# A change to a kernel

A Trainium2 kernel in Tile for eight cores. Each change is traced through the code before it is run; then its result is given, and at the end why.

## The inputs

From the reference program:

~~~python
D_MODEL = 1024
BATCH = 1
SEQ = 512
DEPTH = 2
POOL_WINDOWS = (2, 4, 8, 16)
N_POOL_GROUPS = len(POOL_WINDOWS)
POOL_WIDTH = D_MODEL // 2
POOL_GROUP = POOL_WIDTH // N_POOL_GROUPS
RET_HEADS = 4
RET_QK_DIM = 64
RET_V_DIM = 128
RET_WIDTH = RET_HEADS * RET_V_DIM
RET_CHUNK = 128
ROPE_BASE = 10000.0
AB_SPLITS = (POOL_WIDTH,
             POOL_WIDTH + RET_HEADS * RET_QK_DIM,
             POOL_WIDTH + 2 * RET_HEADS * RET_QK_DIM,
             POOL_WIDTH + 2 * RET_HEADS * RET_QK_DIM + RET_WIDTH)
AB_IN = POOL_WIDTH + 2 * RET_HEADS * RET_QK_DIM + 2 * RET_WIDTH
AB_OUT_IN = POOL_WIDTH + RET_WIDTH
HGRN_HEADS = 8
HGRN_EXPAND = 128
HGRN_FDIM = HGRN_HEADS * HGRN_EXPAND
HGRN_V_DIM = D_MODEL // HGRN_HEADS
HGRN_CHUNK = 32
C_SPLITS = (HGRN_FDIM, 2 * HGRN_FDIM, 2 * HGRN_FDIM + D_MODEL)
C_IN = 2 * HGRN_FDIM + 2 * D_MODEL
PEER_HEADS = 8
PEER_NKEYS = 128
PEER_EXPERTS = PEER_NKEYS * PEER_NKEYS
PEER_KEY_DIM = 256
PEER_HALF = PEER_KEY_DIM // 2
def setup_float32(seed: int = 0) -> dict:
    key = jax.random.key(0)
    ks = jax.random.split(key, 16)
    def nrm(k, shape, scale):
        return jax.random.normal(k, shape, jnp.float32) * scale
    return {
        "x": nrm(ks[0], (BATCH, SEQ, D_MODEL), 1.0),
        "ab_w_in": nrm(ks[1], (N_EVEN, D_MODEL, AB_IN), D_MODEL ** -0.5),
        "pool_w": nrm(ks[2], (N_EVEN, N_POOL_GROUPS, POOL_GROUP, POOL_GROUP), POOL_GROUP ** -0.5),
        "pool_scale": 1.0 + nrm(ks[3], (N_EVEN, POOL_WIDTH), 0.02),
        "ret_norm_g": 1.0 + nrm(ks[4], (N_EVEN, RET_WIDTH), 0.02),
        "ab_w_out": nrm(ks[5], (N_EVEN, AB_OUT_IN, D_MODEL), AB_OUT_IN ** -0.5 * DN_BETA),
        "c_w_in": nrm(ks[6], (N_ODD, D_MODEL, C_IN), D_MODEL ** -0.5),
        "hgrn_lb": nrm(ks[7], (DEPTH, HGRN_FDIM), 0.1),
        "hgrn_norm_g": 1.0 + nrm(ks[8], (N_ODD, HGRN_HEADS * HGRN_V_DIM), 0.02),
        "c_w_out": nrm(ks[9], (N_ODD, D_MODEL, D_MODEL), D_MODEL ** -0.5 * DN_BETA),
        "peer_w_q": nrm(ks[10], (DEPTH, D_MODEL, PEER_HEADS * PEER_KEY_DIM), D_MODEL ** -0.5),
        "peer_sub_keys": nrm(ks[11], (DEPTH, PEER_HEADS, 2, PEER_NKEYS, PEER_HALF), PEER_HALF ** -0.5),
        "peer_u": nrm(ks[12], (DEPTH, PEER_EXPERTS, D_MODEL), D_MODEL ** -0.5),
        "peer_v": nrm(ks[13], (DEPTH, PEER_EXPERTS, D_MODEL), PEER_HEADS ** -0.5 * DN_BETA),
        "ln_g": 1.0 + nrm(ks[14], (DEPTH, 2, D_MODEL), 0.02),
        "ln_b": nrm(ks[15], (DEPTH, 2, D_MODEL), 0.02),
    }
def setup_float32(seed=0):
    import zlib
    import numpy as np
    out = dict(_drawn_inputs(seed))
    spreads = {}
    factors = {'pool_scale': 6.879, 'ret_norm_g': 8.0, 'hgrn_norm_g': 8.0}
    for name, (base, spread) in spreads.items():
        noise = np.random.default_rng([zlib.crc32(name.encode()), seed]).standard_normal(out[name].shape)
        drawn = base * np.exp(spread * noise) if base else spread * noise
        out[name] = jnp.asarray(drawn.astype(out[name].dtype))
    for name, factor in factors.items():
        out[name] = (out[name] * factor).astype(out[name].dtype)
    return out
def setup_inputs():
    return {k: jnp.asarray(v).astype(jnp.bfloat16) for k, v in setup_float32(0).items()}
~~~

## The kernel

This version passes the check below. Parts that the changes do not touch are left out, as marked.

~~~python
import math
import numpy as np
import ml_dtypes
import concourse.bass as bass
from concourse import mybir
BF = mybir.dt.bfloat16
F32 = mybir.dt.float32
I32 = mybir.dt.int32
ALU = mybir.AluOpType
ACT = mybir.ActivationFunctionType
AX = mybir.AxisListType
GROUPS = [list(range(8))]
ALPHA = 4 ** 0.25
EPS = 1e-5
# ... lines 15 to 21 stand in the diff
    return {"peer_u": (None, c, None), "peer_v": (None, c, None)}
def _tables():
    bf = ml_dtypes.bfloat16
    ident = np.eye(128, dtype=np.float32)
# ... lines 26 to 41 stand in the diff
        o += v.shape[1]
    cb = np.concatenate(list(parts.values()), 1).astype(bf)
# ... lines 44 to 49 stand in the diff
    inv = 1.0 / (10000.0 ** np.linspace(0.0, 1.0, 32))
    for c in range(8):
        h, half = c % 4, c // 4
        own = half * 256 + np.arange(256)
        pos = np.concatenate([own, (1 - half) * 256 + np.arange(256)])
        lg = math.log1p(-2.0 ** (-5 - h))
        for lo, n, fac in ((0, 512, np.exp(lg * (256.0 - pos)) / 8), (512, 256, np.exp(lg * (own - 256.0)))):
            p = pos[:n]
            ang = inv[:, None] * p[None, :]
            co, si = np.cos(ang) * fac, np.sin(ang) * fac
            rope[c, :, 0, lo:lo + n] = np.concatenate([co, co])
            rope[c, :, 1, lo:lo + n] = np.concatenate([-si, si])
        w = WINDOWS[h]
        d = own[None, :] - pos[:, None]
        m = (d >= 0).astype(np.float32)
# ... lines 65 to 78 stand in the diff
        nc.sync.dma_start(out=out, in_=in_)
    import contextlib
    with contextlib.ExitStack() as st:
        cst = st.enter_context(tc.sbuf_pool(name="cst", bufs=1))
        tabs = st.enter_context(tc.sbuf_pool(name="tabs", bufs=1))
        ar = st.enter_context(tc.sbuf_pool(name="ar", bufs=1))
        ust = st.enter_context(tc.sbuf_pool(name="ust", bufs=2))
        big = st.enter_context(tc.sbuf_pool(name="big", bufs=1))
        wk = st.enter_context(tc.sbuf_pool(name="wk", bufs=1))
        oh = st.enter_context(tc.sbuf_pool(name="oh", bufs=2))
        ps = st.enter_context(tc.psum_pool(name="ps", bufs=4))
        pg = st.enter_context(tc.psum_pool(name="pg", bufs=2))
        pt = st.enter_context(tc.psum_pool(name="pt", bufs=2))
        def mm(shape=None, name="mm"):
            return ps.tile(shape or [128, 512], F32, name=name, tag="mm")
        cb = cst.tile(list(cb_np.shape), BF, name="cb")
        dma(cb[:, 0:128], cb_d[:, 0:128])
        C = {k: cb[:, o:o + n] for k, (o, n) in offs.items()}
# ... lines 97 to 101 left out
        wqk = ar.tile([128, 8, 128], BF, name="wqk", offset=OFF["wqk"])
        wvug = ar.tile([128, 8, 384], BF, name="wvug", offset=OFF["wvug"])
        dma(wqk[:, :, 64:128], w_in[:, :, bass.ds(head * 64 + 768, 64)])
        dma(wqk[:, :, 0:64], w_in[:, :, bass.ds(head * 64 + 512, 64)])
        dma(wvug[:, :, 0:128], w_in[:, :, bass.ds(head * 128 + 1024, 128)])
        dma(wvug[:, :, 128:256], w_in[:, :, bass.ds(head * 128, 128)])
        rope = ar.tile([64, 2, 768], F32, name="rope", offset=OFF["rope"])
        dma(rope[:], rope_d[bass.ds(pid, 1)].rearrange("c p a t -> p (c a) t"))
        dma(wvug[:, :, 256:384], w_in[:, :, bass.ds(head * 128 + 1536, 128)])
        cpm = ar.tile([128, 4, 2, 256], BF, name="cpm", offset=OFF["cpm"])
        dma(cpm[:].rearrange("p a b t -> p (a b t)"), cp_d[bass.ds(pid, 1)].rearrange("c p j w t -> p (c j w t)"))
        rows = wk.tile([72, 128], BF, name="rows", tag="rows")
        dma(rows[0:32, :], ins["ln_g"].rearrange("l j (k p) -> (l j k) p", p=128))
        dma(rows[32:64, :], ins["ln_b"].rearrange("l j (k p) -> (l j k) p", p=128))
        dma(rows[64:65, :], ins["pool_scale"][:, bass.ds(head * 128, 128)])
        dma(rows[65:66, :], ins["ret_norm_g"][:, bass.ds(head * 128, 128)])
        dma(rows[66:67, :], ins["hgrn_norm_g"][:, bass.ds(pid * 128, 128)])
        dma(rows[67:69, :], ins["hgrn_lb"][:, bass.ds(pid * 128, 128)])
        poolw = wk.tile([128, 128], BF, name="poolw", tag="poolw")
        dma(poolw[:], ins["pool_w"][0, bass.ds(head, 1)].rearrange("g c d -> c (g d)"))
# ... lines 122 to 142 stand in the diff
            if flip[0]:
                nc.scalar.copy(out=out, in_=in_)
            else:
                nc.vector.tensor_copy(out=out, in_=in_)
        def transpose8(dst, src_of):
            tp = pt.tile([128, 8, 128], BF, name="tp", tag="tp")
            for k in range(8):
# ... lines 150 to 178 stand in the diff
                kw = dict(repeat=repeat) if repeat else dict(rearrange=rearrange)
                inc = cc.remote_dma_broadcast_einops(out, in_, remote_sem=cc.sems[0], **kw)
                cc.wait_inc(cc.sems[0], inc, acquire=[out])
        def rstd_of(mean, sq, n, name):
            st_ = ar.tile([128, 2, n], F32, name=name + "_st", offset=OFF["st256"]) if n == 256 else wk.tile([128, 2, n], F32, name=name + "_st", tag=name + "_st")
            nc.scalar.activation(st_[:, 0], mean, ACT.Square)
            nc.vector.tensor_tensor(out=st_[:, 1], in0=sq, in1=st_[:, 0], op=ALU.subtract)
            nc.vector.tensor_scalar(out=st_[:, 1], in0=st_[:, 1], scalar1=0.0, scalar2=None, op0=ALU.max)
# ... lines 187 to 192 stand in the diff
            nc.scalar.activation(rs[:, :, 1, :], r, ACT.Square)
            sp = pg.tile([128, 2, 32], F32, name="ln_ps", tag="pg")
# ... lines 195 to 201 stand in the diff
            h = wk.tile([128, 8, 32], BF, name="ln_h", tag=f"ln_h{z}")
            gc, bc_ = [cols[:, o + li * 8:o + li * 8 + 8].unsqueeze(2).to_broadcast([128, 8, 32]) for o in (0, 32)]
            nc.vector.tensor_tensor(out=zt[:], in0=zt[:], in1=gc, op=ALU.mult)
            nc.vector.tensor_tensor(out=h[:], in0=zt[:], in1=bc_, op=ALU.add)
            if gather is not None:
                exchange(gather[:, z].rearrange("p r k t -> p r (k t)"), h[:].rearrange("p k t -> p (k t)"), repeat="R p f -> S p R f")
            res = None
            if need_res:
                res = wk.tile([128, 8, 32], F32, name="res", tag=f"res{z}")
                nc.gpsimd.tensor_tensor(out=res[:], in0=zt[:], in1=bc_, op=ALU.add)
            return h, res
        def layer_norms(r_of, li, need_res=True, gather=True):
            hall = big.tile([128, 2, 8, 8, 32], BF, name="hall", tag="hall") if gather else None
            hr = [layer_norm(r_of(z), li, z, need_res, hall) for z in range(2)]
            return [a for a, _ in hr], [b for _, b in hr], hall
        def mix_out(y_of, wout, res):
            o = mm([128, 8, 64], "mix_ps")
            for m in range(8):
                for k in range(8):
                    nc.tensor.matmul(o[:, m, :], lhsT=wout[:, k, m * 128:(m + 1) * 128], rhs=y_of(k), start=k == 0, stop=k == 7)
            def r_of(z):
                r = wk.tile([128, 8, 32], F32, name="mix_r", tag=f"mix_r{z}")
# ... lines 224 to 262 stand in the diff
                    out=cand[:, :, o:o + na * nb].rearrange("p t (a b) -> p t a b", b=nb),
                    in0=vt16[:, :, 0, a0:a0 + na].unsqueeze(3).to_broadcast([128, 2, na, nb]),
                    in1=vt16[:, :, 1, 0:nb].unsqueeze(2).to_broadcast([128, 2, na, nb]), op=ALU.add)
                o += na * nb
# ... lines 267 to 358 stand in the diff
                nc.vector.scalar_tensor_tensor(out=r[:], in0=res[z][:], scalar=ALPHA, in1=fp[:], op0=ALU.mult, op1=ALU.add)
                return r[:]
            return r_of
        def silu_gate(out, g_ps, gcol, n):
            th = ar.tile([128, n], F32, name="th", offset=OFF["th1"] if n == 512 else OFF["th0"])
            nc.scalar.activation(th[:], g_ps, ACT.Tanh, scale=0.5)
            nc.vector.tensor_scalar(out=th[:], in0=th[:], scalar1=1.0, scalar2=0.5, op0=ALU.add, op1=ALU.mult)
            nc.vector.scalar_tensor_tensor(out=out, in0=g_ps, scalar=gcol, in1=th[:], op0=ALU.mult, op1=ALU.mult)
        xT = big.tile([128, 8, 512], BF, name="xT", tag="hall")
        for a in range(4):
            transpose8(xT[:, :, a * 128:(a + 1) * 128], lambda k: x_sb[:, a, k * 128:(k + 1) * 128])
        wrot = ar.tile([128, 8, 128], BF, name="wrot", offset=OFF["wrot"])
        nc.gpsimd.tensor_copy(out=wrot[:].rearrange("p k (a b c) -> p k a b c", b=2, c=32)[:, :, :, 0, :],
                              in_=wqk[:].rearrange("p k (a b c) -> p k a b c", b=2, c=32)[:, :, :, 1, :])
        nc.gpsimd.tensor_copy(out=wrot[:].rearrange("p k (a b c) -> p k a b c", b=2, c=32)[:, :, :, 1, :],
                              in_=wqk[:].rearrange("p k (a b c) -> p k a b c", b=2, c=32)[:, :, :, 0, :])
# ... lines 375 to 380 stand in the diff
            for w_, p_ in ((wqk, p0), (wrot, p1)):
                for k in range(8):
                    nc.tensor.matmul(p_[0:64, 0:n], lhsT=w_[:, k, c0:c0 + 64], rhs=xT[:, k, 0:n], start=k == 0, stop=k == 7)
            t0 = ar.tile([64, 2, 512], F32, name="t0", offset=OFF["t0"])
            nc.vector.tensor_tensor(out=t0[:, 0, 0:n], in0=p0[0:64, 0:n], in1=rope[:, 0, lo:lo + n], op=ALU.mult)
            nc.vector.tensor_tensor(out=t0[:, 1, 0:n], in0=p1[0:64, 0:n], in1=rope[:, 1, lo:lo + n], op=ALU.mult)
            nc.vector.tensor_tensor(out=kq[:, lo:lo + n], in0=t0[:, 0, 0:n], in1=t0[:, 1, 0:n], op=ALU.add)
        vu = ar.tile([128, 4, 256], BF, name="vu", offset=OFF["vu"])
        for a in range(4):
            vp = mm([128, 256], "vu_ps")
# ... lines 391 to 397 left out
        nc.tensor.transpose(cp_[:, 0:69], rows[0:69, :], C["ident"][0:69, 0:69])
# ... lines 399 to 402 left out
        snd0 = ar.tile([128, 2, 4, 2, 64], BF, name="snd0", offset=OFF["snd0"])
# ... lines 404 to 406 left out
        pT = ar.tile([128, 256], BF, name="pT", offset=OFF["pT"])
        nc.scalar.copy(out=pT[:], in_=pp[:])
# ... lines 409 to 414 left out
            nc.tensor.transpose(xop[:, k, :], xo[:, k * 128:(k + 1) * 128], C["ident"][0:64, 0:64])
        res0 = [wk.tile([128, 8, 32], F32, name="res", tag=f"res{z}") for z in range(2)]
        for z in range(2):
            nc.scalar.copy(out=res0[z][:], in_=xop[:, :, 32 * z:32 * z + 32])
        scT = ar.tile([128, 4, 256], BF, name="scT", offset=OFF["scT"])
# ... lines 420 to 426 left out
        os_ = ar.tile([128, 2, 256], BF, name="os_", offset=OFF["os_"])
        nc.vector.tensor_copy(out=os_[:, 0], in_=op_[:])
        nc.scalar.activation(os_[:, 1], op_[:], ACT.Square)
        sp = mm([128, 2, 256], "rl_ps")
        nc.tensor.matmul(sp[:].rearrange("p a t -> p (a t)"), lhsT=C["ones_e"], rhs=os_[:].rearrange("p a t -> p (a t)"), start=True, stop=True)
        rst = rstd_of(sp[:, 0], sp[:, 1], 256, "rl")
        mean_sb = ar.tile([128, 256], F32, name="mean_sb", offset=OFF["mean_sb"])
        nc.scalar.copy(out=mean_sb[:], in_=sp[:, 0])
        nc.gpsimd.tensor_tensor(out=sg0[:], in0=sg0[:], in1=rst, op=ALU.mult)
        yb = ar.tile([128, 256], F32, name="yb", offset=OFF["yb"])
        nc.vector.tensor_tensor(out=yb[:], in0=op_[:], in1=mean_sb[:], op=ALU.subtract)
        nc.vector.tensor_tensor(out=snd0[:, 0, :, 1, :], in0=yb[:].rearrange("p (b t) -> p b t", t=64), in1=sg0[:].rearrange("p (b t) -> p b t", t=64), op=ALU.mult)
        nc.gpsimd.tensor_copy(out=snd0[:, 1, :, 1, :], in_=snd0[:, 0, :, 1, :])
        rcv0 = ar.tile([128, 8, 2, 64], BF, name="rcv0", offset=OFF["rcv0"])
        exchange(rcv0[:].rearrange("p r a t -> p r (a t)"), snd0[:].rearrange("p c b a t -> p (c b) (a t)"), rearrange="R p S f -> S p R f")
        ysel = ar.tile([128, 4, 2, 64], BF, name="ysel", offset=OFF["ysel"])
        vhalf = nc.vector.partition_id() // 4
        nc.vector.tensor_copy(out=ysel[:], in_=rcv0[:, bass.ds(vhalf * 4, 4)])
# ... lines 445 to 463 stand in the diff
        nc.vector.tensor_scalar(out=lbt[:, 1:2], in0=lbt[:, 0:1], scalar1=0.5, scalar2=0.5, op0=ALU.mult, op1=ALU.add)
        nc.vector.tensor_scalar(out=lbt[:, 2:3], in0=lbt[:, 0:1], scalar1=-0.5, scalar2=0.5, op0=ALU.mult, op1=ALU.add)
        def proj(b):
            p_ = mm([128, 8, 2, 32], f"c{b}_ps")
            for z in range(2):
                for k in range(8):
                    nc.tensor.matmul(p_[:, :, z, :], lhsT=cw[:, b, k, :], rhs=hall[:, z, :, k, :], start=k == 0, stop=k == 7)
            return p_[:].rearrange("p r z t -> p (r z t)")
        fz = proj(1)
        sig = ar.tile([128, 512], F32, name="sig", offset=OFF["sig"])
        nc.scalar.activation(sig[:], fz, ACT.Tanh, scale=0.5)
        kk = ar.tile([128, 512], F32, name="kk", offset=OFF["kk"])
# ... lines 476 to 479 left out
        sg1 = ar.tile([128, 512], F32, name="sg1", offset=OFF["sg1"])
        silu_gate(sg1[:], gz, cols[:, 66:67], 512)
        logf = ar.tile([128, 512], F32, name="logf", offset=OFF["logf"])
        nc.scalar.activation(logf[:], sig[:], ACT.Ln, scale=lbt[:, 2:3], bias=lbt[:, 1:2])
        bc = ar.tile([128, 512], F32, name="bc", offset=OFF["bc"])
        nc.vector.tensor_tensor_scan(out=bc[:], data0=C["scan0"], data1=logf[:], initial=0.0, op0=ALU.mult, op1=ALU.add)
        eb = ar.tile([128, 512], F32, name="eb", offset=OFF["eb"])
# ... lines 487 to 490 left out
        qin = ar.tile([128, 512], BF, name="qin", offset=OFF["qin"])
        nc.vector.tensor_tensor(out=qin[:], in0=qz, in1=eb[:], op=ALU.mult)
        kin = ar.tile([128, 512], BF, name="kin", offset=OFF["kin"])
        nc.gpsimd.tensor_tensor(out=kk[:], in0=kk[:], in1=enb[:], op=ALU.mult)
        nc.vector.tensor_copy(out=kin[:], in_=kk[:])
        kout = ar.tile([128, 512], BF, name="kout", offset=OFF["kout"])
# ... lines 497 to 499 left out
        vT = ar.tile([128, 512], BF, name="vT", offset=OFF["vT"])
        nc.scalar.copy(out=vT[:], in_=proj(2))
        vi = ar.tile([128, 4, 128], BF, name="vi", offset=OFF["vi"])
        vm = ar.tile([128, 4, 4, 128], BF, name="vm", offset=OFF["vm"])
        tpv = pt.tile([128, 4, 128], BF, name="tpv", tag="tp")
        for a in range(4):
            nc.tensor.transpose(tpv[:, a], vT[:, a * 128:(a + 1) * 128], C["ident"])
        nc.scalar.copy(out=vi[:], in_=tpv[:])
# ... lines 508 to 510 left out
        koT = ar.tile([128, 4, 128], BF, name="koT", offset=OFF["koT"])
        tpk = pt.tile([128, 4, 128], BF, name="tpk", tag="tp")
        for a in range(4):
            nc.tensor.transpose(tpk[:, a], kout[:, a * 128:(a + 1) * 128], C["ident"])
        nc.scalar.copy(out=koT[:], in_=tpk[:])
        stt = ar.tile([128, 16, 128], BF, name="stt", offset=OFF["stt"])
        sf = ar.tile([128, 2, 128], F32, name="sf", offset=OFF["sf"])
# ... lines 518 to 530 left out
        s1 = ar.tile([128, 4, 128], BF, name="s1", offset=OFF["s1"])
        for a in range(4):
            sp = mm([128, 128], "s1_ps")
            nc.tensor.matmul(sp[:], lhsT=kin[:, a * 128:(a + 1) * 128], rhs=qin[:, a * 128:(a + 1) * 128], start=True, stop=True)
            nc.vector.tensor_tensor(out=s1[:, a], in0=sp[:], in1=C["causal"], op=ALU.mult)
# ... lines 536 to 542 left out
        osq = ar.tile([128, 512], BF, name="osq", offset=OFF["osq"])
        nc.scalar.activation(osq[:], oT[:], ACT.Square)
        ms = mm([128, 512], "ms_ps")
        nc.tensor.matmul(ms[:], lhsT=C["ones_e"], rhs=osq[:], start=True, stop=True)
        rr = ar.tile([128, 512], F32, name="rr", offset=OFF["rr"])
        nc.scalar.activation(rr[:], ms[:], ACT.Ln, bias=epsb[:])
        nc.scalar.activation(rr[:], rr[:], ACT.Exp, scale=-0.5)
        nc.vector.tensor_tensor(out=sg1[:], in0=oT[:], in1=sg1[:], op=ALU.mult)
        yT = ar.tile([128, 512], BF, name="yT", offset=OFF["yT"])
        nc.vector.tensor_tensor(out=yT[:], in0=sg1[:], in1=rr[:], op=ALU.mult)
        rcv1 = ar.tile([128, 8, 64], BF, name="rcv1", offset=OFF["rcv1"])
# ... lines 554 to 560 stand in the diff
            for a in range(2):
                nc.tensor.transpose(op4[:, a], h[z][:, 4 * a:4 * a + 4, :].rearrange("p k t -> p (k t)"), C["ident"])
            osb = ar.tile([128, 256], BF, name="osb", offset=OFF[f"osb{z}"])
            nc.scalar.copy(out=osb[:], in_=op4[:].rearrange("p a d -> p (a d)"))
            oall = big.tile([128, 8, 256], BF, name="oall", tag="hall" if z else "b8a")
            exchange(oall[:], osb[:], repeat="R p f -> S p R f")
# ... lines 567 to 570 left out
~~~

## The check

Each version is built for the chip and then run in the instruction-level simulator with its race detector on. The run must end, and the outputs must be finite and agree with the reference within bounds. A version can fail by a data race, a semaphore race, a deadlock, NaN or inf, wrong values, a read of memory that it has not written, or a refusal by the build. The simulator fills memory that was never written with NaN and refuses most reads of bytes that still belong to an earlier tile. Tile gives a tile its slot at its first write; tiles of one tag take their slots in the order in which the code first writes them, while other ready work may be reordered; a deadlock over slots is found when the kernel is built.

## Change 1, to the kernel above

~~~diff
--- before.py
+++ after.py
@@ -15,7 +15,7 @@
 WINDOWS = (2, 4, 8, 16)
 NBLK = [(0, 1, 16), (1, 1, 8), (2, 2, 5), (4, 4, 3), (8, 8, 1)]
 NCAND = sum(na * nb for _, na, nb in NBLK)
-OFF = {'wvug': 0, 'rope': 6144, 't0': 12288, 'yb': 12288, 'mean_sb': 13312, 'scT': 14336, 'vm': 0, 'stt': 4096, 'sig': 8192, 'kk': 10240, 'bc': 12288, 'rr': 14336, 'wqk': 16384, 'wrot': 18432, 'cpm': 20480, 'kq': 24576, 'vu': 26112, 'sg': 28160, 'th0': 29184, 'snd0': 30208, 'pT': 32256, 'os_': 32768, 'rcv0': 33792, 'ysel': 35840, 'xo': 36864, 'st256': 38912, 'sg1': 16384, 'logf': 18432, 'eb': 20480, 'qin': 22528, 'kin': 23552, 'kout': 24576, 'vT': 25600, 'vi': 26624, 'koT': 27648, 'sf': 28672, 's1': 29696, 'osq': 30720, 'yT': 31744, 'rcv1': 32768, 'th1': 33792, 'qT0': 16384, 'se0': 17408, 'vt160': 19456, 'idx_i0': 19712, 'idx0': 19968, 'cand0': 20096, 'best0': 20544, 'bm0': 20672, 'eg0': 20800, 'zs0': 20928, 'ijg0': 20960, 'abi0': 21152, 'rep0': 21408, 'pad0': 23456, 'sc0': 24224, 'osb0': 24416, 'qT1': 24928, 'se1': 25952, 'vt161': 28000, 'idx_i1': 28256, 'idx1': 28512, 'cand1': 28640, 'best1': 29088, 'bm1': 29216, 'eg1': 29344, 'zs1': 29472, 'ijg1': 29504, 'abi1': 29696, 'rep1': 29952, 'pad1': 32000, 'sc1': 32768, 'osb1': 32960}
+OFF = {'wvug': 0, 'rope': 6144, 't0': 12288, 'yb': 12288, 'mean_sb': 13312, 'scT': 14336, 'vm': 0, 'stt': 4096, 'sig': 8192, 'kk': 10240, 'bc': 12288, 'rr': 14336, 'wqk': 16384, 'wrot': 18432, 'cpm': 20480, 'kq': 24576, 'vu': 26112, 'sg': 28160, 'th0': 29184, 'snd0': 30208, 'pT': 32256, 'os_': 32768, 'rcv0': 33792, 'ysel': 35840, 'xo': 36864, 'st256': 38912, 'sg1': 16384, 'logf': 18432, 'eb': 20480, 'qin': 22528, 'kin': 23552, 'kout': 24576, 'vT': 25600, 'vi': 26624, 'koT': 27648, 'sf': 28672, 's1': 29696, 'osq': 30720, 'yT': 31744, 'rcv1': 32768, 'th1': 33792, 'qT0': 16384, 'se0': 17408, 'vt160': 19456, 'idx_i0': 19712, 'idx0': 19968, 'cand0': 20096, 'best0': 20544, 'bm0': 20672, 'eg0': 20800, 'zs0': 20928, 'ijg0': 20960, 'abi0': 21152, 'rep0': 21408, 'pad0': 23456, 'sc0': 24992, 'osb0': 25184, 'ssc0': 21408, 'rsc0': 17408, 'qT1': 25696, 'se1': 26720, 'vt161': 28768, 'idx_i1': 29024, 'idx1': 29280, 'cand1': 29408, 'best1': 29856, 'bm1': 29984, 'eg1': 30112, 'zs1': 30240, 'ijg1': 30272, 'abi1': 30464, 'rep1': 30720, 'pad1': 32768, 'sc1': 34304, 'osb1': 34496, 'ssc1': 30720, 'rsc1': 26720}
 TC = 8
 def input_shard_spec():
     c = ("core_a", "core_b", "hbm")
@@ -26,16 +26,13 @@
     ones_d = np.full((128, 128), 1.0 / 1024, np.float32)
     ones_e = np.full((128, 128), 1.0 / 128, np.float32)
     iota_m = np.tile(np.repeat(np.arange(128, dtype=np.float32), TC), (128, 1))
-    sel = np.zeros((128, 32), np.float32)
-    sel[np.arange(128), np.arange(128) % 32] = 1
     s = np.arange(128)
     causal = ((s[:, None] // 32 == s[None, :] // 32) & (s[:, None] <= s[None, :])).astype(np.float32)
     vmask = (s[:, None] // 32 == np.arange(4)[None, :]).astype(np.float32)
-    hmask = (s[:, None] // 32 == np.arange(64)[None, :] // 16).astype(np.float32)
     iota_a = np.tile(np.tile(np.arange(16, dtype=np.float32), 64), (128, 1))
     scan0 = np.tile((np.arange(512) % 32 != 0).astype(np.float32), (128, 1))
-    parts = dict(ident=ident, ones_d=ones_d, ones_e=ones_e,  sel=sel, causal=causal, vmask=vmask,
-                 hmask=hmask, iota_a=iota_a, scan0=scan0, iota_m=iota_m)
+    parts = dict(ident=ident, ones_d=ones_d, ones_e=ones_e, causal=causal, vmask=vmask,
+                 iota_a=iota_a, scan0=scan0, iota_m=iota_m)
     offs, o = {}, 0
     for k, v in parts.items():
         offs[k] = (o, v.shape[1])
@@ -44,6 +41,7 @@
     key_iota = np.tile(np.arange(128, dtype=np.int32), (128, 4))
     ab = np.concatenate([(np.arange(a0, a0 + na)[:, None] * 16 + np.arange(nb)[None, :]).ravel() for a0, na, nb in NBLK])
     ci = np.concatenate([key_iota, np.tile(ab.astype(np.int32), (128, 2))], 1).astype(np.int32)
+    hs = np.broadcast_to(np.eye(8, dtype=np.float32)[:, None, :], (8, 128, 8)).astype(bf)
     rope = np.zeros((8, 64, 2, 768), np.float32)
     cm = np.zeros((8, 128, 4, 256), np.float32)
     pm = np.zeros((8, 128, 4, 256), np.float32)
@@ -65,14 +63,15 @@
         cm[c] = m.reshape(4, 128, 256).transpose(1, 0, 2)
         q = ((d >= 0) & (d < w)) / np.minimum(own + 1, w)[None, :] - (d == 0)
         pm[c] = q.reshape(4, 128, 256).transpose(1, 0, 2)
-    return cb, offs, ci, rope, np.stack([cm, pm], 3).astype(bf)
+    return cb, offs, ci, rope, np.stack([cm, pm], 3).astype(bf), hs
 def kernel(tc, ins, outs):
     nc = tc.nc
-    cb_np, offs, ci_np, rope_np, cp_np = _tables()
+    cb_np, offs, ci_np, rope_np, cp_np, hs_np = _tables()
     cb_d = nc.inline_tensor(cb_np, name="tab_bf")
     ci_d = nc.inline_tensor(ci_np, name="tab_int")
     rope_d = nc.inline_tensor(rope_np, name="tab_rope")
     cp_d = nc.inline_tensor(cp_np, name="tab_masks")
+    hs_d = nc.inline_tensor(np.ascontiguousarray(hs_np), name="tab_head")
     pid = nc.sync.partition_id()
     head, half = pid % 4, pid // 4
     def dma(out, in_):
@@ -122,21 +121,23 @@
         dma(cb[:, 128:], cb_d[:, 128:])
         xo = ar.tile([64, 1024], BF, name="xo", offset=OFF["xo"])
         dma(xo[:], xv[bass.ds(pid * 64, 64), :])
+        hs = cst.tile([128, 8], BF, name="hs")
+        dma(hs[:], hs_d[bass.ds(pid, 1)].rearrange("c p h -> p (c h)"))
         cint = cst.tile(list(ci_np.shape), I32, name="cint")
         epsb = cst.tile([128, 1], F32, name="epsb")
         nc.vector.memset(epsb[:], EPS)
         def load_wout(name):
             t = big.tile([128, 8, 1024], BF, name="wout", tag="wout")
-            dma(t[:], ins[name][0].rearrange("(k p) d -> p k d", p=128))
+            wv_ = ins[name][0].rearrange("(k p) d -> p k d", p=128)
+            for a in range(4):
+                dma(t[:, 2 * a:2 * a + 2], wv_[:, 2 * a:2 * a + 2])
             return t
         def load_peer_q(l):
-            skn = ust.tile([128, 16, 128], BF, name="skn", tag="us")
-            dma(skn[:], ins["peer_sub_keys"][l].rearrange("h q k d -> k (h q) d"))
-            wqa = big.tile([128, 4, 2048], BF, name="wqa", tag="act")
-            wqb = big.tile([128, 4, 2048], BF, name="wqb", tag="gr")
-            dma(wqa[:], ins["peer_w_q"][l, 0:512].rearrange("(k p) c -> p k c", p=128))
-            dma(wqb[:], ins["peer_w_q"][l, 512:1024].rearrange("(k p) c -> p k c", p=128))
-            return skn, (wqa, wqb)
+            skn = wk.tile([128, 2, 128], BF, name="skn", tag="skn")
+            dma(skn[:], ins["peer_sub_keys"][l, bass.ds(pid, 1)].rearrange("h q k d -> k (h q) d"))
+            wq = big.tile([128, 8, 256], BF, name="wq", tag="wq")
+            dma(wq[:], ins["peer_w_q"][l].rearrange("(k p) c -> p k c", p=128)[:, :, bass.ds(pid * 256, 256)])
+            return skn, wq
         flip = [0]
         def evac(out, in_):
             flip[0] ^= 1
@@ -150,29 +151,31 @@
                 nc.tensor.transpose(tp[:, k, :], src_of(k), C["ident"])
             evac(dst, tp[:])
         def prep_keys(skn):
-            skT = wk.tile([128, 16, 128], BF, name="skT", tag="skT")
-            for z in range(2):
-                transpose8(skT[:, 8 * z:8 * z + 8, :], lambda k: skn[:, 8 * z + k, :])
+            skT = wk.tile([128, 2, 128], BF, name="skT", tag="skT")
+            tp = pt.tile([128, 2, 128], BF, name="tp", tag="tp")
+            for p in range(2):
+                nc.tensor.transpose(tp[:, p], skn[:, p], C["ident"])
+            nc.vector.tensor_copy(out=skT[:], in_=tp[:])
             return skT
         def load_u(l):
-            ut = []
+            ut = [tabs.tile([128, 8, 512], BF, name=f"ut{q}", tag=f"ut{q}") for q in range(4)]
             uv = ins["peer_u"][l].rearrange("(i p) d -> p i d", p=128)
+            yield ut
             for q in range(8):
-                if q % 2 == 0:
-                    ut.append(tabs.tile([128, 8, 512], BF, name=f"ut{q // 2}", tag=f"ut{q // 2}"))
                 us = ust.tile([128, 2, 1024], BF, name="us", tag="us")
                 dma(us[:], uv[:, 2 * q:2 * q + 2, :])
                 for i in range(2):
                     e = (2 * q + i) % 4
-                    transpose8(ut[-1][:, :, e * 128:(e + 1) * 128], lambda k: us[:, i, k * 128:(k + 1) * 128])
-            return ut
-        def load_v(l):
-            vt = []
+                    transpose8(ut[q // 2][:, :, e * 128:(e + 1) * 128], lambda k: us[:, i, k * 128:(k + 1) * 128])
+                    yield
+        def load_v(l, hall):
+            vt = [tabs.tile([128, 16, 256], BF, name=f"vtab{q}", tag=f"vtab{q}") for q in range(4)]
             vv = ins["peer_v"][l].rearrange("(i p) d -> p i d", p=128)
             for q in range(4):
-                vt.append(tabs.tile([128, 16, 256], BF, name=f"vtab{q}", tag=f"vtab{q}"))
+                nc.gpsimd.tensor_copy(out=vt[q][0:1, 0, 0:1], in_=hall[0:1, 1, 0, 0, 0:1])
+            for q in range(4):
                 for a in range(2):
-                    dma(vt[-1][:, 8 * a:8 * a + 8, :], vv[:, 8 * a:8 * a + 8, 256 * q:256 * q + 256])
+                    dma(vt[q][:, 8 * a:8 * a + 8, :], vv[:, 8 * a:8 * a + 8, 256 * q:256 * q + 256])
             return vt
         def exchange(out, in_, repeat=None, rearrange=None):
             with tc.collective(replica_groups=GROUPS, shared_outs=[out], sems=1) as cc:
@@ -187,6 +190,21 @@
             nc.scalar.activation(st_[:, 0], st_[:, 1], ACT.Ln, bias=epsb[:])
             nc.scalar.activation(st_[:, 1], st_[:, 0], ACT.Exp, scale=-0.5)
             return st_[:, 1]
+        def rsqrt_newton(mean, sq, z):
+            w = wk.tile([128, 3, 32], F32, name="nw", tag=f"nw{z}")
+            v, y, a = w[:, 0], w[:, 1], w[:, 2]
+            tt, ts, stt = nc.vector.tensor_tensor, nc.vector.tensor_scalar, nc.vector.scalar_tensor_tensor
+            nc.vector.tensor_copy(out=y, in_=mean)
+            tt(out=a, in0=y, in1=y, op=ALU.mult)
+            tt(out=v, in0=sq, in1=a, op=ALU.subtract)
+            ts(out=v, in0=v, scalar1=0.0, scalar2=EPS, op0=ALU.max, op1=ALU.add)
+            ts(out=y.bitcast(I32), in0=v.bitcast(I32), scalar1=1, scalar2=None, op0=ALU.logical_shift_right)
+            ts(out=y.bitcast(I32), in0=y.bitcast(I32), scalar1=-1.0, scalar2=float(0x5f3759df), op0=ALU.mult, op1=ALU.add)
+            for _ in range(3):
+                tt(out=a, in0=y, in1=y, op=ALU.mult)
+                stt(out=a, in0=a, scalar=-0.5, in1=v, op0=ALU.mult, op1=ALU.mult)
+                stt(out=y, in0=a, scalar=1.5, in1=y, op0=ALU.add, op1=ALU.mult)
+            return y
         def layer_norm(r, li, z, need_res, gather):
             rs = wk.tile([128, 8, 2, 32], BF, name="ln_rs", tag=f"ln_rs{z}")
             nc.vector.tensor_copy(out=rs[:, :, 0, :], in_=r)
@@ -195,7 +213,7 @@
             for k in range(8):
                 nc.tensor.matmul(sp[:].rearrange("p a t -> p (a t)"), lhsT=C["ones_d"],
                                  rhs=rs[:, k].rearrange("p a t -> p (a t)"), start=k == 0, stop=k == 7)
-            rst = rstd_of(sp[:, 0], sp[:, 1], 32, f"ln{z}")
+            rst = rsqrt_newton(sp[:, 0], sp[:, 1], z)
             zt = wk.tile([128, 8, 32], F32, name="ln_z", tag=f"ln_z{z}")
             nc.vector.tensor_tensor(out=zt[:], in0=r, in1=sp[:, 0].unsqueeze(1).to_broadcast([128, 8, 32]), op=ALU.subtract)
             nc.vector.tensor_tensor(out=zt[:], in0=zt[:], in1=rst.unsqueeze(1).to_broadcast([128, 8, 32]), op=ALU.mult)
@@ -224,39 +242,40 @@
                 nc.vector.scalar_tensor_tensor(out=r[:], in0=res[z], scalar=ALPHA, in1=o[:, :, 32 * z:32 * z + 32], op0=ALU.mult, op1=ALU.add)
                 return r[:]
             return r_of
-        def route(z, h, skT, wq):
-            def T(name, shape, dt):
-                return ar.tile(shape, dt, name=name, offset=OFF[name + str(z)])
-            qT = T("qT", [128, 16, 32], BF)
-            qp = mm([128, 16, 32], "q_ps")
-            for g in range(16):
+        def T(z, name, shape, dt):
+            return ar.tile(shape, dt, name=name, offset=OFF[name + str(z)])
+        def queries(z, hall, wq):
+            qT = T(z, "qT", [128, 2, 256], BF)
+            qp = mm([128, 2, 256], "q_ps")
+            for p in range(2):
                 for k in range(8):
-                    nc.tensor.matmul(qp[:, g, :], lhsT=wq[k // 4][:, k % 4, g * 128:(g + 1) * 128], rhs=h[:, k, :], start=k == 0, stop=k == 7)
+                    nc.tensor.matmul(qp[:, p, :].rearrange("p (r t) -> p r t", t=32), lhsT=wq[:, k, p * 128:(p + 1) * 128], rhs=hall[:, z, :, k, :], start=k == 0, stop=k == 7)
             nc.scalar.copy(out=qT[:], in_=qp[:])
-            se = T("se", [128, 2, 2, 128], F32)
+            return qT
+        def scores(z, qT, skT):
+            se = T(z, "se", [128, 2, 2, 128], F32)
             sp = mm([128, 2, 2, 128], "s_ps")
             for a in range(2):
-                for hh in range(4):
-                    for p in range(2):
-                        hp = (4 * a + hh) * 2 + p
-                        nc.tensor.matmul(sp[32 * hh:32 * hh + 32, a, p, :], lhsT=qT[:, hp, :], rhs=skT[:, hp, :], start=True, stop=True,
-                                         tile_position=(0, 32 * hh))
+                for p in range(2):
+                    nc.tensor.matmul(sp[:, a, p, :], lhsT=qT[:, p, a * 128:(a + 1) * 128], rhs=skT[:, p, :], start=True, stop=True)
             nc.vector.scalar_tensor_tensor(
                 out=se[:].rearrange("p a b c -> p (a b c)").bitcast(I32),
                 in0=sp[:].rearrange("p a b c -> p (a b c)").bitcast(I32), scalar=-128, in1=cint[:, 0:512],
                 op0=ALU.bitwise_and, op1=ALU.bitwise_or)
-            vt16 = T("vt16", [128, 2, 2, 16], F32)
+            return se
+        def topk_a(z, se):
+            vt16 = T(z, "vt16", [128, 2, 2, 16], F32)
             for o_ in (0, 8):
                 for a in range(2):
                     for p in range(2):
                         nc.vector.max(out=vt16[:, a, p, o_:o_ + 8], in_=se[:, a, p, :])
                         if o_ == 0:
                             nc.vector.match_replace(out=se[:, a, p, :], in_to_replace=vt16[:, a, p, 0:8], in_values=se[:, a, p, :], imm_value=-3e38)
-            idx_i = T("idx_i", [128, 64], I32)
+            idx_i = T(z, "idx_i", [128, 64], I32)
             nc.vector.tensor_scalar(out=idx_i[:], in0=vt16[:].rearrange("p a b c -> p (a b c)").bitcast(I32), scalar1=127, scalar2=None, op0=ALU.bitwise_and)
-            idx = T("idx", [128, 2, 2, 16], BF)
-            nc.gpsimd.tensor_copy(out=idx[:].rearrange("p a b c -> p (a b c)"), in_=idx_i[:])
-            cand = T("cand", [128, 2, NCAND], F32)
+            idx = T(z, "idx", [128, 2, 2, 16], BF)
+            nc.vector.tensor_copy(out=idx[:].rearrange("p a b c -> p (a b c)"), in_=idx_i[:])
+            cand = T(z, "cand", [128, 2, NCAND], F32)
             o = 0
             for a0, na, nb in NBLK:
                 nc.vector.tensor_tensor(
@@ -267,92 +286,144 @@
             cflat = cand[:].rearrange("p t c -> p (t c)").bitcast(I32)
             nc.vector.scalar_tensor_tensor(out=cflat, in0=cflat, scalar=-256, in1=cint[:, 512:512 + 2 * NCAND],
                                            op0=ALU.bitwise_and, op1=ALU.bitwise_or)
-            best = T("best", [128, 2, 16], F32)
+            best = T(z, "best", [128, 2, 16], F32)
             for o_ in (0, 8):
                 for a in range(2):
                     nc.vector.max(out=best[:, a, o_:o_ + 8], in_=cand[:, a, :])
                     if o_ == 0:
                         nc.vector.match_replace(out=cand[:, a, :], in_to_replace=best[:, a, 0:8], in_values=cand[:, a, :], imm_value=-3e38)
             bflat = best[:].rearrange("p t k -> p (t k)").bitcast(I32)
-            abi = T("abi", [128, 2, 32], I32)
+            abi = T(z, "abi", [128, 2, 32], I32)
             nc.vector.tensor_scalar(out=abi[:, 0], in0=bflat, scalar1=4, scalar2=15, op0=ALU.logical_shift_right, op1=ALU.bitwise_and)
             nc.vector.tensor_scalar(out=abi[:, 1], in0=bflat, scalar1=15, scalar2=None, op0=ALU.bitwise_and)
-            rep_ = T("rep", [128, 2, 2, 16, 16], BF)
+            return best, idx, abi
+        def topk_b(z, best, idx, abi):
+            rep_ = T(z, "rep", [128, 2, 2, 16, 16], BF)
             rflat = rep_[:].rearrange("p q t k a -> p (q t k a)")
             nc.scalar.copy(out=rep_[:].rearrange("p q t k a -> p (q t k) a"), in_=abi[:].rearrange("p q k -> p (q k)").unsqueeze(2).to_broadcast([128, 64, 16]))
-            bm = T("bm", [128, 2, 16], F32)
+            bm = T(z, "bm", [128, 2, 16], F32)
             nc.vector.tensor_tensor(out=bm[:], in0=best[:], in1=best[:, :, 0:1].to_broadcast([128, 2, 16]), op=ALU.subtract)
-            eg = T("eg", [128, 2, 16], F32)
+            eg = T(z, "eg", [128, 2, 16], F32)
             nc.scalar.activation(eg[:], bm[:], ACT.Exp)
             nc.vector.tensor_tensor(out=rflat, in0=rflat, in1=C["iota_a"], op=ALU.is_equal)
-            ijg = T("ijg", [128, 3, 2, 16], BF)
+            ijg = T(z, "ijg", [128, 3, 2, 16], BF)
             for p in range(2):
                 nc.vector.tensor_tensor(out=rep_[:, p], in0=rep_[:, p], in1=idx[:, :, p, :].unsqueeze(2).to_broadcast([128, 2, 16, 16]), op=ALU.mult)
             with nc.allow_low_precision("small integers"):
                 nc.vector.tensor_reduce(out=ijg[:, 0:2].rearrange("p q t k -> p (q t k)"), in_=rep_[:].rearrange("p q t k a -> p (q t k) a"), axis=AX.X, op=ALU.add)
-            zs = T("zs", [128, 2], F32)
+            zs = T(z, "zs", [128, 2], F32)
             nc.vector.tensor_reduce(out=zs[:], in_=eg[:], axis=AX.X, op=ALU.add)
             nc.vector.reciprocal(out=zs[:], in_=zs[:])
             nc.vector.tensor_tensor(out=ijg[:, 2], in0=eg[:], in1=zs[:].unsqueeze(2).to_broadcast([128, 2, 16]), op=ALU.mult)
-            pad = T("pad", [128, 6, 4, 16], BF)
-            nc.vector.tensor_tensor(out=pad[:], in0=ijg[:].rearrange("p q t k -> p (q t) k").unsqueeze(2).to_broadcast([128, 6, 4, 16]),
-                                    in1=C["hmask"].rearrange("p (h k) -> p h k", k=16).unsqueeze(1).to_broadcast([128, 6, 4, 16]), op=ALU.mult)
-            tp = pg.tile([128, 3, 32], F32, name="ijg_ps", tag="pg")
+            pad = T(z, "pad", [128, 6, 8, 16], BF)
+            nc.vector.tensor_tensor(out=pad[:], in0=ijg[:].rearrange("p q t k -> p (q t) k").unsqueeze(2).to_broadcast([128, 6, 8, 16]),
+                                    in1=hs[:].unsqueeze(1).unsqueeze(3).to_broadcast([128, 6, 8, 16]), op=ALU.mult)
+            return pad
+        def send_sc(z, pad):
+            tp = pt.tile([128, 3, 2, 128], BF, name="sc_tp", tag="tp")
             for q in range(3):
                 for a in range(2):
-                    nc.tensor.matmul(tp[64 * a:64 * a + 64, q, :], lhsT=pad[:, 2 * q + a].rearrange("p h k -> p (h k)"), rhs=C["sel"], start=True, stop=True)
-            sc = T("sc", [128, 3, 32], BF)
-            nc.vector.tensor_copy(out=sc[:], in_=tp[:])
+                    nc.tensor.transpose(tp[:, q, a], pad[:, 2 * q + a].rearrange("p h k -> p (h k)"), C["ident"])
+            ssc = T(z, "ssc", [128, 8, 3, 32], BF)
+            nc.scalar.copy(out=ssc[:], in_=tp[:].rearrange("p q a (r t) -> p (a r) q t", t=32))
+            rsc = T(z, "rsc", [128, 8, 3, 32], BF)
+            exchange(rsc[:].rearrange("p r q t -> p r (q t)"), ssc[:].rearrange("p r q t -> p r (q t)"), rearrange="R p S f -> S p R f")
+            return rsc
+        def sum_sc(z, rsc):
+            tp = pg.tile([128, 3, 32], F32, name="ijg_ps", tag="pg")
+            for r in range(8):
+                nc.tensor.matmul(tp[:].rearrange("p q t -> p (q t)"), lhsT=C["ident"], rhs=rsc[:, r].rearrange("p q t -> p (q t)"), start=r == 0, stop=r == 7)
+            sc = T(z, "sc", [128, 3, 32], BF)
+            nc.scalar.copy(out=sc[:], in_=tp[:])
             return sc
-        def gates(z, sc, g_recv):
-            gs = ar.tile([128, 8, 16, 32], BF, name="gs", offset=8192 * z)
+        def gate_block(z, c, sc, gs):
             im = C["iota_m"].rearrange("p (i t) -> p i t", t=TC)
-            for c in range(32 // TC):
-                at = oh.tile([128, 128, TC], BF, name="at", tag="at")
-                bt = oh.tile([128, 128, TC], BF, name="bt", tag="bt")
-                si, sj, sg_ = [sc[:, q, c * TC:(c + 1) * TC].unsqueeze(1).to_broadcast([128, 128, TC]) for q in range(3)]
-                nc.vector.tensor_tensor(out=bt[:], in0=sj, in1=im, op=ALU.is_equal)
-                nc.vector.tensor_tensor(out=at[:], in0=si, in1=im, op=ALU.is_equal)
-                nc.vector.tensor_tensor(out=at[:], in0=at[:], in1=sg_, op=ALU.mult)
-                for t4 in range(TC // 4):
-                    gp = pg.tile([128, 4, 128], F32, name="g_ps", tag="pg")
-                    for u in range(4):
-                        nc.tensor.matmul(gp[:, u, :], lhsT=bt[:, :, 4 * t4 + u], rhs=at[:, :, 4 * t4 + u], start=True, stop=True)
-                    t0_ = c * TC + 4 * t4
-                    nc.scalar.copy(out=gs[:].rearrange("p r i t -> p (r i) t")[:, :, t0_:t0_ + 4].rearrange("p i t -> p t i"), in_=gp[:])
-            exchange(g_recv[:, z].rearrange("p r i t -> p r (i t)"), gs[:].rearrange("p r i t -> p r (i t)"), rearrange="R p S f -> S p R f")
-        def peer(h, hall, res, skT, wq, ut, vt):
-            scs = [route(z, h[z], skT, wq) for z in range(2)]
-            g_recv = big.tile([128, 2, 8, 16, 32], BF, name="gr", tag="gr")
-            for z in range(2):
-                gates(z, scs[z], g_recv)
-            act = big.tile([128, 16, 2, 8, 32], BF, name="act", tag="act")
-            for i in range(16):
+            at = oh.tile([128, 128, TC], BF, name="at", tag="at")
+            bt = oh.tile([128, 128, TC], BF, name="bt", tag="bt")
+            si, sj, sg_ = [sc[:, q, c * TC:(c + 1) * TC].unsqueeze(1).to_broadcast([128, 128, TC]) for q in range(3)]
+            nc.vector.tensor_tensor(out=bt[:], in0=sj, in1=im, op=ALU.is_equal)
+            nc.vector.tensor_tensor(out=at[:], in0=si, in1=im, op=ALU.is_equal)
+            nc.vector.tensor_tensor(out=at[:], in0=at[:], in1=sg_, op=ALU.mult)
+            for t4 in range(TC // 4):
+                gp = pg.tile([128, 4, 128], F32, name="g_ps", tag="pg")
+                for u in range(4):
+                    nc.tensor.matmul(gp[:, u, :], lhsT=bt[:, :, 4 * t4 + u], rhs=at[:, :, 4 * t4 + u], start=True, stop=True)
+                t0_ = c * TC + 4 * t4
+                nc.scalar.copy(out=gs[:].rearrange("p r i t -> p (r i) t")[:, :, t0_:t0_ + 4].rearrange("p i t -> p t i"), in_=gp[:])
+        def peer(l, hall, res, skT, wq, ut, vt, mid, side):
+            def u(i):
                 up = mm([128, 2, 8, 32], "u_ps")
                 for k in range(8):
                     nc.tensor.matmul(up[:].rearrange("p z r t -> p (z r t)"), lhsT=ut[i // 4][:, k, (i % 4) * 128:(i % 4 + 1) * 128],
                                      rhs=hall[:, :, :, k, :], start=k == 0, stop=k == 7)
                 nc.scalar.activation(act[:, i], up[:], ACT.Gelu)
+            def gx(z):
+                exchange(g_recv[:, z].rearrange("p r i t -> p r (i t)"), gs[z][:].rearrange("p r i t -> p r (i t)"), rearrange="R p S f -> S p R f")
+            def mults(z):
+                for i in range(16):
+                    nc.vector.tensor_tensor(out=act[:, i, z], in0=act[:, i, z], in1=g_recv[:, z, :, i, :], op=ALU.mult)
+            def v(z, d):
+                vp = mm([128, 8, 32], "v_ps")
+                for i in range(16):
+                    nc.tensor.matmul(vp[:].rearrange("p r t -> p (r t)"), lhsT=vt[d // 2][:, i, (d % 2) * 128:(d % 2 + 1) * 128],
+                                     rhs=act[:, i, z].rearrange("p r t -> p (r t)"), start=i == 0, stop=i == 15)
+                evac(snds[z][:, :, d, :], vp[:])
+            def vx(z):
+                exchange(rcvs[:, z].rearrange("p r k t -> p r (k t)"), snds[z][:].rearrange("p r k t -> p r (k t)"), rearrange="R p S f -> S p R f")
+            qT = [queries(z, hall, wq) for z in range(2)]
+            se = [scores(z, qT[z], skT) for z in range(2)]
+            st_ = topk_a(0, se[0])
+            pad0 = topk_b(0, *st_)
+            act = big.tile([128, 16, 2, 8, 32], BF, name="act", tag="act")
+            for i in range(5):
+                u(i)
+            rsc0 = send_sc(0, pad0)
+            st_ = topk_a(1, se[1])
+            u(5)
+            u(6)
+            u(7)
+            sc0 = sum_sc(0, rsc0)
+            pad1 = topk_b(1, *st_)
+            u(8)
+            u(9)
+            rsc1 = send_sc(1, pad1)
+            g_recv = big.tile([128, 2, 8, 16, 32], BF, name="gr", tag="gr")
+            gs = [ar.tile([128, 8, 16, 32], BF, name="gs", offset=8192 * z) for z in range(2)]
+            gate_block(0, 0, sc0, gs[0])
+            u(10)
+            gate_block(0, 1, sc0, gs[0])
+            u(11)
+            gate_block(0, 2, sc0, gs[0])
+            sc1 = sum_sc(1, rsc1)
+            u(12)
+            gate_block(0, 3, sc0, gs[0])
+            gx(0)
+            u(13)
+            gate_block(1, 0, sc1, gs[1])
+            u(14)
+            gate_block(1, 1, sc1, gs[1])
+            u(15)
+            mid(g_recv)
+            mults(0)
+            gate_block(1, 2, sc1, gs[1])
+            gate_block(1, 3, sc1, gs[1])
+            gx(1)
+            snds = [ar.tile([128, 8, 8, 32], BF, name="snd", offset=8192 * z) for z in range(2)]
+            for d in range(4):
+                v(0, d)
+                side()
+            mults(1)
+            for d in range(4, 8):
+                v(0, d)
+                side()
             rcvs = big.tile([128, 2, 8, 8, 32], BF, name="rcv", tag="gr")
-            fps = []
-            for z in range(2):
-                for i in range(0, 16, 4):
-                    a_ = act[:, i:i + 4, z]
-                    for r in range(1):
-                        for ii in range(4):
-                            nc.vector.tensor_tensor(out=act[:, i + ii, z], in0=act[:, i + ii, z], in1=g_recv[:, z, :, i + ii, :], op=ALU.mult)
-            for z in range(2):
-                snd = ar.tile([128, 8, 8, 32], BF, name="snd", offset=8192 * z)
-                for d in range(8):
-                    vp = mm([128, 8, 32], "v_ps")
-                    for i in range(16):
-                        nc.tensor.matmul(vp[:].rearrange("p r t -> p (r t)"), lhsT=vt[d // 2][:, i, (d % 2) * 128:(d % 2 + 1) * 128],
-                                         rhs=act[:, i, z].rearrange("p r t -> p (r t)"), start=i == 0, stop=i == 15)
-                    evac(snd[:, :, d, :], vp[:])
-                rcv = rcvs[:, z]
-                exchange(rcv.rearrange("p r k t -> p r (k t)"), snd[:].rearrange("p r k t -> p r (k t)"), rearrange="R p S f -> S p R f")
+            vx(0)
+            for d in range(8):
+                v(1, d)
+                side()
+            vx(1)
             def r_of(z):
-                fp = mm([128, 8, 32], "f_ps")
+                fp = pg.tile([128, 8, 32], F32, name="f_ps", tag="pg")
                 for s in range(8):
                     nc.tensor.matmul(fp[:].rearrange("p k t -> p (k t)"), lhsT=C["ident"], rhs=rcvs[:, z, s].rearrange("p k t -> p (k t)"), start=s == 0, stop=s == 7)
                 r = wk.tile([128, 8, 32], F32, name="ffn_r", tag=f"mix_r{z}")
@@ -375,6 +446,8 @@
         dma(cint[:], ci_d[:, :])
         wout0 = load_wout("ab_w_out")
         skn0, wq0 = load_peer_q(0)
+        lu = load_u(0)
+        ut0 = next(lu)
         kq = ar.tile([64, 768], BF, name="kq", offset=OFF["kq"])
         for lo, n, c0 in ((0, 512, 64), (512, 256, 0)):
             p0, p1 = mm([128, 512], "qk0"), mm([128, 512], "qk1")
@@ -445,19 +518,25 @@
         r_of = mix_out(lambda k: ysel[:, k % 4, k // 4, :], wout0, [t[:] for t in res0])
         h, res, hall = layer_norms(r_of, 0)
         skT0 = prep_keys(skn0)
-        ut0 = load_u(0)
-        vt0 = load_v(0)
-        cw = big.tile([128, 4, 8, 128], BF, name="cw", tag="b8a")
-        r_of = peer(h, hall, res, skT0, wq0, ut0, vt0)
+        for _ in lu:
+            pass
+        vt0 = load_v(0, hall)
+        later = {}
+        def mid(g_recv):
+            cw = big.tile([128, 4, 8, 128], BF, name="cw", tag="b8a")
+            cwv = ins["c_w_in"][0].rearrange("(k p) c -> p k c", p=128)
+            nc.gpsimd.tensor_copy(out=cw[0:1, 0, 0, 0:1], in_=g_recv[0:1, 0, 0, 0, 0:1])
+            for b in (1, 3, 0, 2):
+                dma(cw[:, b], cwv[:, :, bass.ds(pid * 128 + 1024 * b, 128)])
+            later.update(cw=cw, q=load_peer_q(1), wout=load_wout("c_w_out"), lu=load_u(1))
+            later["ut"] = next(later["lu"])
+        EN = mybir.EngineType
+        MAN = {EN.PE, EN.DVE, EN.Activation, EN.SP, EN.Pool}
+        with tc.manual_schedule(engines=MAN):
+            r_of = peer(0, hall, res, skT0, wq0, ut0, vt0, mid, lambda: next(later["lu"]))
         h, res, hall = layer_norms(r_of, 1)
-        cwv = ins["c_w_in"][0].rearrange("(k p) c -> p k c", p=128)
-        for b in range(4):
-            dma(cw[:, b], cwv[:, :, bass.ds(pid * 128 + 1024 * b, 128)])
-        wout1 = load_wout("c_w_out")
-        skn1, wq1 = load_peer_q(1)
-        ut1 = load_u(1)
+        cw, (skn1, wq1), wout1, ut1 = later["cw"], later["q"], later["wout"], later["ut"]
         skT1 = prep_keys(skn1)
-        vt1 = load_v(1)
         lbt = cst.tile([128, 3], F32, name="lbt")
         nc.vector.tensor_tensor(out=lbt[:, 0:1], in0=cols[:, 68:69], in1=cols[:, 67:68], op=ALU.subtract)
         nc.scalar.activation(lbt[:, 0:1], lbt[:, 0:1], ACT.Tanh, scale=0.5)
@@ -554,7 +633,9 @@
         exchange(rcv1[:], yT[:].rearrange("p (s t) -> p s t", t=64), rearrange="R p S f -> S p R f")
         r_of = mix_out(lambda k: rcv1[:, k, :], wout1, [t[:] for t in res])
         h, res, hall = layer_norms(r_of, 2)
-        r_of = peer(h, hall, res, skT1, wq1, ut1, vt1)
+        vt1 = load_v(1, hall)
+        with tc.manual_schedule(engines=MAN):
+            r_of = peer(1, hall, res, skT1, wq1, ut1, vt1, lambda g: None, lambda: None)
         h, _, _ = layer_norms(r_of, 3, need_res=False, gather=False)
         for z in range(2):
             op4 = pt.tile([128, 2, 128], BF, name="out_ps", tag="tp")
~~~

### Trace

1. The diff in its order.
- `OFF`: `pad` doubles, `ssc`/`rsc` are added, and `sc`, `osb` and the z=1 block move.
- Tables: `sel` and `hmask` leave `cb`; `hs` is a new DRAM table with a `cst` tile.
- `load_wout` uses four DMAs. `load_peer_q` loads one head into `wk` tag `skn` and `big` tag `wq`. `prep_keys` shrinks to two transposes.
- `load_u` becomes a generator. `load_v` gains a small GpSimd write from `hall`.
- `rsqrt_newton` replaces `rstd_of` in the layer norm, with tags `nw0`/`nw1`.
- Routing goes one head per core, with an added exchange and `sum_sc`.
- `peer` is interleaved by hand under `manual_schedule`; `f_ps` moves to `pg`; `mid` and `side` prefetch layer 1.

2. Do the arena ranges fit? `ssc` is 8·3·32·2 = 1536 bytes at 21408, inside dead `rep0` (2048 bytes). `rsc` is 1536 bytes at 17408, inside dead `se0`. `pad` is 6·8·16·2 = 1536, so 23456+1536 = 24992 = `sc0`; 24992+192 = 25184; +512 = 25696 = `qT1`. The last is `osb1`, ending at 35008. The arena top remains `st256`, 38912+2048 = 40960. The `rsc` write follows the last `se` reader, the `max` of `topk_a`. The ranges agree.

3. Does the one-head routing compute the same thing? `qT` holds 256 tokens (r, t); `scores` slices `a*128`, so a partition is token 128a+p. `hs[c, p, h]` is eye, so `pad` is nonzero only for head `pid`. The transpose gives row h·16+k, column token. `p q a (r t) -> p (a r) q t` merges a (step 128) and r (step 32, count 4) into 8 destinations. Eight identity matmuls with `start=r == 0` add disjoint heads. Row h·16+k equals the old 64a+16hh+k. The values hold.

4. Is the Newton step legal and accurate? Each DVE instruction has one PSUM tensor: `mean` in the copy, `sq` in the subtract. The bit shift runs on I32; the multiply by -1 and add of 0x5f3759df run in fp32, which rounds low bits only. Three iterations of y(1.5 - 0.5vy²) repair that. `v` is at least EPS, so no infinity arises.

5. Can the generator run out or leave a gap? `next` once returns `ut`; then 8·2 = 16 yields remain. `side()` is called 4+4+8 = 16 times: trip 1 does q=0,i=0, trip 9 does q=4,i=0, trip 16 does q=7,i=1 and stops at its yield. No StopIteration arises and all 16 transposes are issued. Layer 0 drains with `for _ in lu`. The first overwrite of a `ut` slot is after `u(15)`, so no reader of the old table is written later.

6. Can slots of `bufs=1` tags deadlock in the written order? Tag `gr`: `rcvs` is first written at `vx(0)`, after `mults(1)`, the last `g_recv` reader. `snds[0]` reuses `gs[0]`'s range after `gx(0)`; `snds[1]` is first written in `v(1,0)`, after `gx(1)`. `skn`, `wq` and `wout` are rewritten in `mid`, after `prep_keys`, `queries` and `mix_out`. `cw`'s GpSimd write needs `gx(0)`, already issued. In `pg`, `f_ps` and `ln_ps` alternate over two banks, and each reader precedes the next need. No cycle appears.

7. PSUM sizes: `sc_tp` is 3·2·128·2 = 1536 bytes, `qp` and `sp` 2048, `f_ps` 1024. Banks are 4+2+2 = 8. `vt` and `cw` seeds are finite and each is wholly overwritten by the DMAs that follow; Tile orders the two writes.

8. SBUF space, in bytes per partition, each tile padded to 32.
- `cst`: `cb` has 512+4+1024+512+1024 = 3076 columns, 6152, padded 6176. `cint` is 620·4 = 2480, padded 2496. `epsb` 32, `hs` 32, `lbt` 32. `cols` reaches index 68, so at least 276, padded 288. Sum 9056.
- `tabs`: 4·8192 + 4·8192 = 65536. `ar`: 40960. `ust`: 2·4096 = 8192.
- `oh`: two tags, two slots, 2048 each, 8192.
- `big`: `hall` 8192, `wout` 16384, `act` 16384, `gr` 16384, `b8a` 8192, `wq` 4096; sum 69632.
- `wk`: `rows` 256, `poolw` 256, `ln_rs` 2048, `ln_z` 2048, `ln_h` 1024, `res` 2048, `mix_r` 2048, `nw` 768, `skn` 512, `skT` 512; sum 11520.
- Total: 9056+65536+40960+8192+8192+69632+11520 = 213088.

9. Is that under the limit? The Trainium skill's SBUF page gives 224 KiB active less 16 KiB of descriptor scratch, about 208 KiB, which is 212992. The sum is 96 bytes above. The same count for the earlier kernel: `cst` 9216 (`cb` 6368, no `hs`), `big` 65536, `wk` 14336 (`skT` 4096, `ln*_st` 512), the rest equal: 211968, which is 1024 below and agrees with its building.

10. Where does the growth come from? `act` and `gr` stay at 16384 because `act` and `g_recv` are themselves that large, so moving the query weights out frees nothing, and `wq` adds 4096. `skT` returns 3584, `skn` adds 512, `nw` less the old statistics adds 256, and `cst` returns 160: +1120, against 1024 spare. The left-out lines can add tiles but cannot take any of these away. All pools stay open until the `ExitStack` closes, so nothing overlaps.

11. Weighing: routing, generator, slot order and arena aliases close on printed lines. The one fault found is the space total, 96 bytes over a limit stated only approximately; without padding the sum would be 212972, barely inside. If the limit is 208 KiB and padding applies, the build meets this before anything runs. The forecast is a build refusal for lack of SBUF space, with real doubt about the exact limit.

Verdict before the run: the build refuses it (chance of passing: 45 in 100).

### Result

The version was refused by the build.

~~~text
     concourse:_compat.py:1108   offset=20480 bytes=4096 bufs=1 align_bytes=32: bufs=1, kb=4.0
INFO     concourse:_compat.py:1108   offset=12288 bytes=4096 bufs=1 align_bytes=32: bufs=1, kb=4.0
INFO     concourse:_compat.py:1108   offset=0 bytes=4096 bufs=1 align_bytes=32: bufs=1, kb=4.0
INFO     concourse:_compat.py:1108   offset=8192 bytes=4096 bufs=1 align_bytes=32: bufs=1, kb=4.0
INFO     concourse:_compat.py:1108   offset=4096 bytes=4096 bufs=1 align_bytes=32: bufs=1, kb=4.0
INFO     concourse:_compat.py:1108   offset=0 bytes=6144 bufs=1 align_bytes=32: bufs=1, kb=6.0
INFO     concourse:_compat.py:1108   offset=6144 bytes=6144 bufs=1 align_bytes=32: bufs=1, kb=6.0
INFO     concourse:_compat.py:1108   offset=0 bytes=8192 bufs=1 align_bytes=32: bufs=1, kb=8.0
INFO     concourse:_compat.py:1108   offset=8192 bytes=8192 bufs=1 align_bytes=32: bufs=1, kb=8.0
INFO     concourse:_compat.py:1108 ust: 8.0 kb per partition, bufs=2 self.space=<MemoryType.SB: 'SB'>
INFO     concourse:_compat.py:1108   us: bufs=2, kb=4.0
INFO     concourse:_compat.py:1108 big: 68.0 kb per partition, bufs=1 self.space=<MemoryType.SB: 'SB'>
INFO     concourse:_compat.py:1108   wq: bufs=1, kb=4.0
INFO     concourse:_compat.py:1108   b8a: bufs=1, kb=8.0
INFO     concourse:_compat.py:1108   hall: bufs=1, kb=8.0
INFO     concourse:_compat.py:1108   wout: bufs=1, kb=16.0
INFO     concourse:_compat.py:1108   act: bufs=1, kb=16.0
INFO     concourse:_compat.py:1108   gr: bufs=1, kb=16.0
INFO     concourse:_compat.py:1108 wk: 11.25 kb per partition, bufs=1 self.space=<MemoryType.SB: 'SB'>
INFO     concourse:_compat.py:1108   rows: bufs=1, kb=0.25
INFO     concourse:_compat.py:1108   poolw: bufs=1, kb=0.25
INFO     concourse:_compat.py:1108   nw0: bufs=1, kb=0.375
INFO     concourse:_compat.py:1108   nw1: bufs=1, kb=0.375
INFO     concourse:_compat.py:1108   skn: bufs=1, kb=0.5
INFO     concourse:_compat.py:1108   ln_h0: bufs=1, kb=0.5
INFO     concourse:_compat.py:1108   ln_h1: bufs=1, kb=0.5
[cut]
~~~

## Trying a fix

Steps 8 to 10 found it. The log, cut before its final error, confirms `big` 68.0 kb and `wk` 11.25 kb. Putting `st256` over dead `rope` lowers arena `ar` by 2048 and keeps every prefetch.

~~~diff
--- before.py
+++ after.py
@@ -184,5 +184,5 @@
                 cc.wait_inc(cc.sems[0], inc, acquire=[out])
         def rstd_of(mean, sq, n, name):
-            st_ = ar.tile([128, 2, n], F32, name=name + "_st", offset=OFF["st256"]) if n == 256 else wk.tile([128, 2, n], F32, name=name + "_st", tag=name + "_st")
+            st_ = ar.tile([128, 2, n], F32, name=name + "_st", offset=OFF["rope"]) if n == 256 else wk.tile([128, 2, n], F32, name=name + "_st", tag=name + "_st")
             nc.scalar.activation(st_[:, 0], mean, ACT.Square)
             nc.vector.tensor_tensor(out=st_[:, 1], in0=sq, in1=st_[:, 0], op=ALU.subtract)
~~~

The arena now ends with `xo` at 38912, so the sum is 211040, below the 211968 that built. The statistics take bytes 6144 to 8192, whose `rope` readers all precede them; `yb`, `mean_sb` and `scT` start at 12288 or later, and `gs` and `stt` come afterwards. The hand-written schedule was not reached by a run, so a slot deadlock or a race may still show. That is the main risk. Chance of passing: 77 in 100.

The patched version passed the check.

The run confirms that the shorter arena lets the version build and pass in the simulator; the printed log does not show the final error, but the patch changes only where the statistics lie and so how much space the arena takes. It does not fix the limit exactly: 2048 bytes went where 96 were counted over. The patch gives up only the separate range of `st256`, whose `OFF` entry stays unused. Of tiles placed by offset that overlap, Tile makes the later one's first write wait for the last use of the earlier one, and the printed readers of `rope` all stand before the statistics. That `xo` ends the arena likely holds in the left-out lines.

## Why change 1 failed

All open pools must fit together in what a partition offers; the Trainium skill's SBUF page gives that as 224 KiB less the descriptor scratch, about 208 KiB. With `bufs=1` a tag is as large as its largest tile. Before the change the query weights `wqa` and `wqb` shared `act` and `gr`, whose size `act` and `g_recv` set anyway, so they took no space of their own. The change gives them the tag `wq`, which adds 4096 bytes while `act` and `gr` stay as large; the other tiles return less than that, and the sum grows by 1120 bytes to 213088, which is 96 above 208 KiB.

On a chip. The build refuses this version, so no program exists and nothing reaches a chip.

The trace in hindsight. The forecast was right. Steps 8 to 10 decided it and hold. Step 4's "Each DVE instruction has one PSUM tensor" is false as worded: only the `mean` copy and the `sq` subtract of `rsqrt_newton` have one, and its other instructions have none. Step 8 infers 288 bytes for `cols`, whose shape is left out. The result settles step 11's doubt in favour of refusal. The patched version, at a counted 211040, lies below the 211968 of the kernel that built, so its pass places the limit no closer.

To carry over. When a change moves a tile out of a tag it shared into a tag of its own, add up every open pool in padded bytes: the old tag shrinks only if its remaining tiles are smaller.
